# A change to a kernel

A Trainium2 kernel in Tile. Each change is traced through the code before it is run; then its result is given, and at the end why.

## The inputs

From the reference program:

~~~python
D_MODEL = 1024
BATCH = 1
SEQ = 256
DEPTH = 2
N_EVEN = (DEPTH + 1) // 2
N_ODD = DEPTH // 2
D_FF = 2816
EPS = 1e-6
ROPE_THETA = 500000.0
HEAD_DIM = 64
ROT_DIM = HEAD_DIM // 4
Q_BLOCK = 128
NEG = -1e30
BIG = 1e30
LRU_WIDTH = D_MODEL // 2
LRU_BLOCKS = 8
LRU_BLOCK_DIM = LRU_WIDTH // LRU_BLOCKS
CONV_WIDTH = 4
LRU_C = 8.0
MOBA_HEADS = (D_MODEL // 2) // HEAD_DIM
MOBA_WIDTH = MOBA_HEADS * HEAD_DIM
MOBA_BLOCK = 256
MOBA_TOPK = 3
IN0_WIDTH = 2 * LRU_WIDTH + 3 * MOBA_WIDTH
MIX0_WIDTH = LRU_WIDTH + MOBA_WIDTH
NSA_HEADS = D_MODEL // HEAD_DIM
NSA_KV_GROUPS = 2
NSA_HPG = NSA_HEADS // NSA_KV_GROUPS
CMP_LEN = 32
CMP_STRIDE = 16
SEL_BLOCK = 64
SEL_TOPK = 16
WINDOW = 512
CMP_HIDDEN = 128
NSA_QD = NSA_HEADS * HEAD_DIM
NSA_KVD = NSA_KV_GROUPS * HEAD_DIM
IN1_WIDTH = NSA_QD + 6 * NSA_KVD + 3 * NSA_HEADS
MIX1_WIDTH = NSA_QD
kernel_name = "hybrid_lru_moba_nsa_macaron_adaln"
_drawn_inputs = setup_inputs
def setup_inputs(seed: int = 0) -> dict:
    key = jax.random.key(seed)
    ks = jax.random.split(key, 24)
    f32 = jnp.float32
    D = D_MODEL
    def nrm(k, shape, s):
        return s * jax.random.normal(k, shape, f32)
    a8 = jax.random.uniform(ks[14], (N_EVEN, LRU_WIDTH), f32, 0.9, 0.999)
    sig = a8 ** (1.0 / LRU_C)
    return {
        "x": nrm(ks[0], (BATCH, SEQ, D), 1.0),
        "c": nrm(ks[1], (BATCH, D), 1.0),
        "mod_w": nrm(ks[2], (DEPTH, D, 9 * D), 0.5 * D ** -0.5),
        "mod_b": nrm(ks[3], (DEPTH, 9 * D), 0.02),
        "norm_g": 1.0 + nrm(ks[4], (DEPTH, 3, D), 0.05),
        "ffn_w1": nrm(ks[5], (DEPTH, 2, D, 2 * D_FF), D ** -0.5),
        "ffn_w2": nrm(ks[6], (DEPTH, 2, D_FF, D), D_FF ** -0.5),
        "mix0_in_w": nrm(ks[7], (N_EVEN, D, IN0_WIDTH), D ** -0.5),
        "lru_conv_w": nrm(ks[8], (N_EVEN, CONV_WIDTH, LRU_WIDTH), CONV_WIDTH ** -0.5),
        "lru_conv_b": nrm(ks[9], (N_EVEN, LRU_WIDTH), 0.02),
        "lru_wa": nrm(ks[10], (N_EVEN, LRU_BLOCKS, LRU_BLOCK_DIM, LRU_BLOCK_DIM), LRU_BLOCK_DIM ** -0.5),
        "lru_ba": nrm(ks[11], (N_EVEN, LRU_BLOCKS, LRU_BLOCK_DIM), 0.02),
        "lru_wx": nrm(ks[12], (N_EVEN, LRU_BLOCKS, LRU_BLOCK_DIM, LRU_BLOCK_DIM), LRU_BLOCK_DIM ** -0.5),
        "lru_bx": nrm(ks[13], (N_EVEN, LRU_BLOCKS, LRU_BLOCK_DIM), 0.02),
        "lru_lambda": jnp.log(sig) - jnp.log1p(-sig),
        "mix0_out_w": nrm(ks[15], (N_EVEN, MIX0_WIDTH, D), MIX0_WIDTH ** -0.5),
        "mix1_in_w": nrm(ks[16], (N_ODD, D, IN1_WIDTH), D ** -0.5),
        "cmp_pos": nrm(ks[17], (N_ODD, 2, CMP_LEN, HEAD_DIM), 0.1),
        "cmp_w1": nrm(ks[18], (N_ODD, 2, CMP_LEN * HEAD_DIM, CMP_HIDDEN), (CMP_LEN * HEAD_DIM) ** -0.5),
        "cmp_w2": nrm(ks[19], (N_ODD, 2, CMP_HIDDEN, HEAD_DIM), CMP_HIDDEN ** -0.5),
        "mix1_out_w": nrm(ks[20], (N_ODD, MIX1_WIDTH, D), MIX1_WIDTH ** -0.5),
        "final_norm_g": 1.0 + nrm(ks[21], (D,), 0.05),
    }
def setup_inputs(seed=0):
    import zlib
    import numpy as np
    out = dict(_drawn_inputs(seed))
    spreads = {}
    factors = {'norm_g': 2.819, 'lru_conv_b': 4.719, 'lru_ba': 8.0, 'lru_bx': 8.0, 'cmp_pos': 7.337}
    for name, (base, spread) in spreads.items():
        noise = np.random.default_rng([zlib.crc32(name.encode()), seed]).standard_normal(out[name].shape)
        drawn = base * np.exp(spread * noise) if base else spread * noise
        out[name] = __import__('jax').numpy.asarray(drawn.astype(out[name].dtype))
    for name, factor in factors.items():
        out[name] = (out[name] * factor).astype(out[name].dtype)
    return out
~~~

## The kernel

This version passes the check below. Parts that the changes do not touch are left out, as marked.

~~~python
from contextlib import ExitStack
import numpy as np
import concourse.bass as bass
import concourse.tile as tile
from concourse import mybir
from concourse._compat import with_exitstack
F32 = mybir.dt.float32
F32R = mybir.dt.float32r
BF16 = mybir.dt.bfloat16
ACTF = mybir.ActivationFunctionType
ALU = mybir.AluOpType
AX = mybir.AxisListType
P = 128
D = 1024
KD = 8
S = 256
# ... lines 17 to 19 left out
RAW_BUFS = 7
SPL_BUFS = 8
CST = dict(ident=(0, 128), tri=(128, 256), rot=(384, 128), ropec=(512, 256), ropes=(768, 256),
           cmask=(1024, 32), valid=(1056, 2), vsel=(1058, 512))
# ... lines 24 to 27 left out
def ffn_order(head):
# ... lines 29 to 31 left out
    for j in range(head - 2):
        seq.append(("o", j))
# ... lines 34 to 36 left out
class Stream:
    def __init__(self, nc, pool, junk, cond, wst, mst, modraw, items, on_pool):
# ... lines 39 to 41 left out
        self.items = items
        self.dma_ptr = 0
        self.ptr = 0
        self.raw = {}
        self.split = {}
        self.n_split = 0
        self.n_free = 0
        self.done_m = set()
# ... lines 50 to 56 stand in the diff
            self.raw[self.dma_ptr] = t
            self.dma_ptr += 1
# ... lines 59 to 68 stand in the diff
        if self.age == 3:
# ... lines 70 to 75 stand in the diff
                return False
            raw = self.raw.pop(self.ptr)
            h = self.pool.tile([P, 1024], F32R, tag="wh", name="wh", bufs=SPL_BUFS)
            l = self.pool.tile([P, 1024], F32R, tag="wl", name="wl", bufs=SPL_BUFS)
            nc.scalar.activation(out=h, in_=raw, func=ACTF.Copy)
            eng = nc.gpsimd if i in self.on_pool else nc.vector
            eng.tensor_tensor(out=l, in0=raw, in1=h.bitcast(F32), op=ALU.subtract)
            self.split[i] = (h, l)
            self.n_split += 1
# ... lines 85 to 91 stand in the diff
            nc.vector.scalar_tensor_tensor(
                out=self.junk, in0=raw, scalar=1.0, in1=self.cond, op0=ALU.mult, op1=ALU.mult,
                accum_out=self.modraw[i // 8][:, i % 8:i % 8 + 1])
            self.done_m.add(i)
        self.ptr += 1
        self.issue()
        return True
    def bg(self, n=1000):
        while n > 0 and self.step():
            n -= 1
    def fill(self, ahead):
        while self.n_split - self.n_free < ahead and self.step():
            pass
    def need(self, i):
        while i not in self.split:
            assert self.step(), "stream blocked"
# ... lines 108 to 114 stand in the diff
    def free(self, i):
        assert i == self.n_free
        del self.split[i]
        self.n_free += 1
@with_exitstack
def hybrid_trunk_kernel(ctx: ExitStack, tc: tile.TileContext, xT, c, wst, mst, prm_d, cst_d, wab_d, cw1_d, cw2_d,
                        outT, n0, n1):
    nc = tc.nc
    V, A, PE, G = nc.vector, nc.scalar, nc.tensor, nc.gpsimd
# ... lines 124 to 133 stand in the diff
        return accp.tile([P, 512], F32, tag="ob", name="ob")
    def mm(out, lhsT, rhs, start, stop=False):
        PE.matmul(out, lhsT, rhs, start=start, stop=stop, skip_group_check=True)
    def mm3(out, a, b, start, stop=False):
        mm(out, a[0], b[0], start)
        mm(out, a[0], b[1], False)
        mm(out, a[1], b[0], False, stop)
    def split(h, l, src):
        A.activation(out=h, in_=src, func=ACTF.Copy)
        V.tensor_tensor(out=l, in0=src, in1=h.bitcast(F32), op=ALU.subtract)
    def at(w, k):
        return w[0][:, k * P:(k + 1) * P], w[1][:, k * P:(k + 1) * P]
    ctx.enter_context(tc.manual_schedule())
    cond = const.tile([P, D], F32, name="cond")
# ... lines 148 to 150 left out
    x = const.tile([P, KD, S], F32, name="x")
    cst = const.tile([P, NCST], F32, name="cst")
    def C(name):
        o, n = CST[name]
        return cst[:, o:o + n]
# ... lines 156 to 158 left out
    junk = const.tile([P, D], BF16, name="junk")
    modraw = [const.tile([P, 8], F32, name=f"modraw{i}") for i in range(18)]
    modv = [const.tile([P, 8], F32, name=f"modv{i}") for i in range(18)]
    HH = const.tile([P, KD, S + 2], F32R, name="HH")
    HL = const.tile([P, KD, S + 2], F32R, name="HL")
# ... lines 164 to 171 left out
    def hk(k, w=S):
        return HH[:, k, 0:w], HL[:, k, 0:w]
    def preload(func):
        A.activation(out=dummy, in_=epst, func=func)
    nf0, nf = len(ffn_order(4)), len(ffn_order(2))
    base = {}
    off = 0
    for name, n in (("f00", nf0), ("m0", n0), ("f01", nf), ("f10", nf), ("m1", n1), ("f11", nf)):
        base[name] = off
        off += n
    def weave(w0, nw, ms, lead, pool_every=0):
        out, mi = [], 0
        for q in range(nw):
            out.append(("w", w0 + q))
            want = 0 if q < lead else -(-len(ms) * (q + 1 - lead) // (nw - lead - 8))
            while mi < min(want, len(ms)):
# ... lines 188 to 204 stand in the diff
        on_pool |= set([base[name] + 6, base[name] + 7] + list(range(base[name] + 10, base[name] + n - 8, 3)))
    st = Stream(nc, wp, junk, cond, wst, mst, modraw, items, on_pool)
    st.issue(2)
    nc.sync.dma_start(out=x, in_=xT)
    nc.sync.dma_start(out=cst[:, 0:P], in_=cst_d[:, 0:P])
    st.issue()
    nc.sync.dma_start(out=cst[:, P:NCST], in_=cst_d[:, P:NCST])
    ident = C("ident")
    tri = C("tri")
# ... lines 214 to 216 left out
    def softplus():
        lam = PR("lam")
        al, y, z, z2, po, mx = [sp_t[:, i] for i in range(6)]
        V.tensor_scalar(out=mx, in0=lam, scalar1=-1.0, scalar2=0.0, op0=ALU.mult, op1=ALU.max)
        V.scalar_tensor_tensor(out=al, in0=lam, scalar=-1.0, in1=lam, op0=ALU.mult, op1=ALU.min)
        A.activation(out=y, in_=al, func=ACTF.Exp)
        V.tensor_scalar(out=z, in0=y, scalar1=2.0, scalar2=None, op0=ALU.add)
        V.reciprocal(out=z, in_=z)
        V.tensor_tensor(out=z, in0=z, in1=y, op=ALU.mult)
        V.tensor_tensor(out=z2, in0=z, in1=z, op=ALU.mult)
        V.tensor_scalar(out=po, in0=z2, scalar1=1.0 / 19.0, scalar2=1.0 / 17.0, op0=ALU.mult, op1=ALU.add)
        for n in (15, 13, 11, 9, 7, 5, 3, 1):
            V.tensor_tensor(out=po, in0=po, in1=z2, op=ALU.mult)
            V.tensor_scalar(out=po, in0=po, scalar1=1.0 / n, scalar2=None, op0=ALU.add)
        V.tensor_tensor(out=po, in0=po, in1=z, op=ALU.mult)
        V.scalar_tensor_tensor(out=po, in0=po, scalar=2.0, in1=mx, op0=ALU.mult, op1=ALU.add)
        V.tensor_scalar(out=sp8, in0=po, scalar1=8.0, scalar2=None, op0=ALU.mult)
        V.tensor_scalar(out=nsp8, in0=po, scalar1=-8.0, scalar2=None, op0=ALU.mult)
    softplus()
    made = set()
    def mod_chunk(n):
        if n not in made:
            made.add(n)
            st.need_m(8 * n + 7)
            V.tensor_tensor(out=modv[n], in0=modraw[n], in1=PR("mb")[:, 8 * n:8 * n + 8], op=ALU.add)
        return modv[n]
    def gain(l, i, k0=0, k1=KD):
# ... lines 244 to 246 left out
    def params(l, i):
        if (l, i) not in cache:
            a = const.tile([P, 8], F32, name=f"amp{l}{i}")
            V.scalar_tensor_tensor(out=a, in0=mod_chunk(9 * l + 3 * i + 1), scalar=1.0, in1=gain(l, i),
                                   op0=ALU.add, op1=ALU.mult)
# ... lines 252 to 262 left out
    class Stats:
        def __init__(self):
            self.s = tmp.tile([P, 2 * S], F32, tag="sqs", name="sqs", bufs=1)
            self.sq = []
        def add(self, b):
            sq = tmp.tile([P, 2 * S], F32, tag="sq", name="sq", bufs=3)
            A.activation(out=sq, in_=x[:, 2 * b:2 * b + 2].rearrange("p k t -> p (k t)"), func=ACTF.Square)
            self.sq.append(sq)
            if b == 1 or b == 2:
                G.tensor_tensor(out=self.s, in0=self.sq[0] if b == 1 else self.s, in1=sq, op=ALU.add)
        def sums(self):
            self.bank = ob()
            parts = [f[:, o:o + S] for f in (self.s, self.sq[3]) for o in (0, S)]
            for n, f in enumerate(parts):
                for t in range(2):
                    mm(self.bank[:, t:t + 1], f[:, t * P:(t + 1) * P], ones[:, 0:1], n == 0 and t == 0, n == 3)
            rt = tmp.tile([P, 2], F32, tag="rt", name="rt")
            A.activation(out=rt, in_=self.bank[:, 0:2], func=ACTF.Sqrt, scale=1.0 / D, bias=epst)
            rs = tmp.tile([P, 2], F32, tag="rs", name="rs")
            V.reciprocal(out=rs, in_=rt)
            self.dg = tmp.tile([P, S], F32, tag="dg", name="dg", bufs=1)
# ... lines 284 to 286 left out
        def bcast(self):
            mm(self.bank[:, S:2 * S], ones, self.dg, False, True)
            rbs = tmp.tile([P, S], F32, tag="rbs", name="rbs", bufs=1)
            A.activation(out=rbs, in_=self.bank[:, S:2 * S], func=ACTF.Copy)
            return rbs
    def update(d, accs, gate):
# ... lines 293 to 299 stand in the diff
        banks = []
        ws = []
        def group(k):
            for q in range(4):
                mm3(banks[q][:, 0:S + 2], at(ws[q], k), hk(k, S + 2), k == 0, k == KD - 1)
# ... lines 305 to 307 left out
        for b in range(4):
            steps[b]()
            for d in (2 * b, 2 * b + 1):
                update(d, accs, gate)
                A.activation(out=HH[:, d, 0:S], in_=x[:, d], func=ACTF.Identity, scale=amp[:, d:d + 1])
# ... lines 313 to 320 stand in the diff
        for _ in range(4):
            banks.append(ps())
        for k in range(4):
            group(k)
# ... lines 325 to 330 left out
        for i in pieces:
            st.free(i)
        return banks, rbs
    def make_h(ks, rbs, amp, shift, between=None, fills=()):
        ts = {}
        def low(k):
            V.scalar_tensor_tensor(out=HL[:, k, 0:S], in0=ts.pop(k), scalar=shift[:, k:k + 1],
                                   in1=HH[:, k, 0:S].bitcast(F32), op0=ALU.add, op1=ALU.subtract)
        for k in ks:
            t = ts[k] = tmp.tile([P, S], F32, tag="t", name="t", bufs=3)
# ... lines 341 to 344 left out
            if k in fills:
                st.bg(1)
        if between is not None:
            between()
        low(ks[-1])
    def ffn(name, l, i, prev):
        p0 = base[name]
        head = 4 if prev is None else 2
        idx = {key: p0 + q for q, key in enumerate(ffn_order(head))}
        fp = tc.tile_pool(name=f"ffn{name}", bufs=4)
        pool = fp.__enter__() if prev is None else None
        accs = [None] * 4
        gs = {}
        def finish(j, sa, in1):
            g = pool.tile([P, S], F32, tag="g", name="g", bufs=2)
# ... lines 360 to 381 left out
        if prev is None:
# ... lines 383 to 394 left out
            for k in range(KD):
# ... lines 396 to 403 left out
                more = range(ready_q, min(8, 2 * k + 2))
# ... lines 405 to 423 left out
        else:
# ... lines 425 to 429 left out
            for j in range(2):
                ba, bb = banks[2 * j], banks[2 * j + 1]
                ta = pool.tile([P, S], F32, tag="ta", name="ta", bufs=2)
                tb = pool.tile([P, S], F32, tag="tb", name="tb", bufs=2)
                sab = pool.tile([P, 2], F32, tag="sab", name="sab", bufs=2)
# ... lines 435 to 438 left out
                s = pool.tile([P, S], F32, tag="s", name="s", bufs=2)
                A.activation(out=s, in_=ta, func=ACTF.Silu, bias=sab[:, 0:1])
                finish(j, s, lambda g, s: V.scalar_tensor_tensor(out=g, in0=tb, scalar=sab[:, 1:2], in1=s,
                                                                 op0=ALU.add, op1=ALU.mult))
        for j in range(head, NFF):
            if prev is not None and j == head:
                bank = ob()
                for k in range(KD):
                    for half in range(2):
                        w1(j, half, k, bank)
                for h in "ab":
                    st.free(idx[h, j])
            else:
                bank = ps()
                for half in range(2):
                    for k in range(KD):
                        w1(j, half, k, bank)
                    st.free(idx["ab"[half], j])
            evac(j, bank)
            o_all(j - 2)
            if j < NFF - 1:
                st.bg()
            elif name != "f11":
                st.need(base[name] + len(idx) + 5)
            if j == NFF - 3:
                gate = gate_of(l, i)
                if (l, i) != (1, 2):
                    params(l + i // 2, (i + 1) % 3)
        o_all(NFF - 2)
        def step(b):
            o_tile(NFF - 1, 2 * b)
            o_tile(NFF - 1, 2 * b + 1)
# ... lines 471 to 477 stand in the diff
        def scores(t):
            jb = jobs[t]
            s = ps()
            q, k = jb["q"], jb["k"]
            mm(s[:, 0:P], q[:, 0:P], k[:, 0:P], True, True)
            mm(s[:, P:3 * P], q[:, P:2 * P], k[:, 0:2 * P], False, True)
            nm = ap.tile([P, 2], F32, tag="nm", name="nm", bufs=3)
            p = ap.tile([P, 3 * P], F32, tag="p", name="p", bufs=4)
            for o, w, c in ((0, P, 0), (P, 2 * P, 1)):
                V.tensor_tensor_reduce(p[:, o:o + w], s[:, o:o + w], tri[:, 2 * P - w:2 * P], -1.0, 3.0e38,
                                       ALU.add, ALU.min, nm[:, c:c + 1])
            sm = ap.tile([P, 2], F32, tag="sm", name="sm", bufs=3)
# ... lines 490 to 495 left out
        def norm(t):
            nm, p, sm = state[t]
            V.reciprocal(out=sm, in_=sm)
            if jobs[t]["gate"] is not None:
                V.tensor_tensor(out=sm, in0=sm, in1=jobs[t]["gate"], op=ALU.mult)
# ... lines 501 to 503 left out
        def trans(t):
            nm, p, sm = state.pop(t)
            pt = ps()
            for b in range(3):
                PE.transpose(pt[:, b * P:(b + 1) * P], p[:, b * P:(b + 1) * P], ident)
            th = ap.tile([P, 3 * P], F32, tag="pt", name="pt", bufs=3)
            A.activation(out=th, in_=pt[:, 0:3 * P], func=ACTF.Copy)
            state[t] = th
        def pv(t):
            th = state.pop(t)
            jb = jobs[t]
            y = jb["y"]()
            mm(y[:, 0:S], jb["v"](0), th[:, 0:2 * P], jb["first"])
            mm(y[:, P:S], jb["v"](1), th[:, 2 * P:3 * P], False, jb["last"])
# ... lines 518 to 531 left out
    def rope(z, ap):
        rp = ob()
        mm(rp[:, 0:S], C("rot"), z, True, True)
        t1 = ap.tile([P, S], F32, tag="rp1", name="rp1", bufs=2)
        t2 = ap.tile([P, S], F32, tag="rp2", name="rp2", bufs=2)
        V.tensor_tensor(out=t1, in0=z, in1=C("ropec"), op=ALU.mult)
        V.tensor_tensor(out=t2, in0=rp[:, 0:S], in1=C("ropes"), op=ALU.mult)
        V.tensor_tensor(out=t1, in0=t1, in1=t2, op=ALU.add)
        return t1
    def proj(idx, out, between=()):
        w = st.need(idx)
        for k in range(KD):
            mm3(out, at(w, k), hk(k), k == 0, k == KD - 1)
            if k < len(between):
                between[k]()
        st.free(idx)
    def proj2(i0, i1, o0, o1):
        w = [st.need(i0), st.need(i1)]
        for k in range(KD):
            for o, wq in zip((o0, o1), w):
                mm3(o, at(wq, k), hk(k), k == 0, k == KD - 1)
        st.free(i0)
        st.free(i1)
    class OutProj:
        def __init__(self, p0, pool):
            self.p0 = p0
            self.yh = pool.tile([P, KD, S], F32R, name="yh", bufs=1)
# ... lines 559 to 592 stand in the diff
        qb, rbs = transition(prev, amp, shift, [p0 + q for q in range(4)])
        make_h(range(KD), rbs, amp, shift, fills=(1, 3))
        mp_ = tc.tile_pool(name="m0", bufs=1)
        mp = mp_.__enter__()
        op = OutProj(p0 + 20, mp)
# ... lines 598 to 600 left out
        with tc.tile_pool(name="lru", bufs=1) as lp:
# ... lines 602 to 611 left out
            def drain(budget):
                while side and budget > 0:
                    cost, f = side.pop(0)
# ... lines 615 to 629 left out
            def q_done(t):
                V.tensor_scalar(out=qf[0][:, t], in0=aa[:, t], scalar1=sb[:, t:t + 1], scalar2=0.125, op0=ALU.add,
# ... lines 632 to 684 left out
            side.append((0, lambda: preload(ACTF.Gelu_apprx_tanh)))
            vb = [ps(), ps()]
            for q in range(4):
                wh, wl = st.need(p0 + 12 + q)
                for kk in range(2):
                    k = 2 * q + kk
                    sl = slice(kk * 512, kk * 512 + 512)
                    for t in range(2):
                        ts = slice(t * P, (t + 1) * P)
                        mm(vb[t], HH[:, k, ts], wh[:, sl], k == 0)
                        mm(vb[t], HH[:, k, ts], wl[:, sl], False)
                        mm(vb[t], HL[:, k, ts], wh[:, sl], False, k == KD - 1)
                st.free(p0 + 12 + q)
                st.fill(6)
# ... lines 699 to 707 left out
            for t in range(4):
                b = oa()
                proj(p0 + 16 + t, b[:, 0:S])
                A.activation(out=th[:, t], in_=b[:, 0:S], func=ACTF.Gelu_apprx_tanh)
                V.tensor_tensor(out=aa[:, t], in0=rg[:, t], in1=th[:, t], op=ALU.mult)
                st.fill(6)
            preload(ACTF.Exp)
            for t in range(0, 4, 2):
                split(op.yh[:, t:t + 2], op.yl[:, t:t + 2], aa[:, t:t + 2])
        ap_ = tc.tile_pool(name="att0", bufs=2)
        ap = ap_.__enter__()
        jobs = []
        cur = {}
        for hd in range(8):
            i, e = hd // 2, hd % 2
# ... lines 723 to 729 stand in the diff
                split(op.yh[:, 4 + i], op.yl[:, 4 + i], b[:, 0:S])
                op.ready(4 + i)
            jobs.append(dict(q=qf[0][rows, i], k=qf[1][rows, i],
                             v=lambda kt, i=i, e=e: vp[:, kt, i, 64 * e:64 * e + P],
                             y=ytile, first=e == 0, last=e == 1, gate=None, done=done if e == 1 else None))
# ... lines 735 to 747 stand in the diff
            op.step(b)
# ... lines 749 to 755 stand in the diff
        banks, rbs = transition(prev, amp, shift, [p0 + q for q in range(4)])
        make_h(range(KD), rbs, amp, shift, fills=(1, 3))
        mp_ = tc.tile_pool(name="m1", bufs=1)
        mp = mp_.__enter__()
# ... lines 760 to 763 left out
        gts = mp.tile([P, 2, 48], F32, name="gts")
        kbd = mp.tile([P, 32], F32, name="kbd")
        G.memset(kbd, 0.0)
        vb4 = mp.tile([P, 4, P], F32, name="vb4")
        pc = [mp.tile([P, 2 * P], F32, name=f"pc{w}") for w in range(2)]
        cw2 = mp.tile([P, 2, P], F32, name="cw2")
        zk = mp.tile([P, S], F32, name="zk")
        zq = [mp.tile([P, S], F32, name=f"zq{w}") for w in range(2)]
        hid = [mp.tile([P, 2, 16], F32, name=f"hid{w}") for w in range(2)]
        for w in range(2):
# ... lines 774 to 785 stand in the diff
            m = cp.tile([P, 4, S], F32, name="m")
            sb = cp.tile([P, 4], F32, name="sb")
            kc = cp.tile([P, 2, S], F32, name="kc")
            b0, b1 = oa(), oa()
            proj2(p0 + 4, p0 + 5, b0[:, 0:S], b1[:, 0:S])
            for q in range(4):
                V.tensor_tensor(out=m[:, q], in0=banks[q][:, 0:S], in1=rbs, op=ALU.mult)
                V.tensor_copy(out=sb[:, q:q + 1], in_=banks[q][:, S:S + 1])
                A.activation(out=kc[:, q] if q < 2 else kf[:, q - 2], in_=m[:, q], func=ACTF.Identity,
                             bias=sb[:, q:q + 1])
            xx = []
            for w in range(2):
                t = cp.tile([P, 2, S], F32, name=f"xx{w}")
                for half in range(2):
                    for g in range(2):
                        nc.sync.dma_start(out=t[64 * half:64 * half + 64, g], in_=kc[64 * g:64 * g + 64, w])
                xx.append(t)
# ... lines 803 to 806 left out
            do_q(0, b0[:, 0:S])
            do_q(1, b1[:, 0:S])
            vb = [ps(), ps()]
            for q in range(3):
                wh, wl = st.need(p0 + 6 + q)
                for k in range(3 * q, min(3 * q + 3, KD)):
                    sl = slice((k - 3 * q) * 304, (k - 3 * q) * 304 + 304)
                    for t in range(2):
                        ts = slice(t * P, (t + 1) * P)
                        o = vb[t][:, 0:304]
                        mm(o, HH[:, k, ts], wh[:, sl], k == 0)
                        mm(o, HH[:, k, ts], wl[:, sl], False)
                        mm(o, HL[:, k, ts], wh[:, sl], False, k == KD - 1)
                st.free(p0 + 6 + q)
                st.fill(6)
            for t in range(2):
                A.activation(out=gts[:, t], in_=vb[t][:, 256:304], func=ACTF.Sigmoid)
# ... lines 824 to 828 left out
            for w in range(2):
                t = cp.tile([P, 16, 2, 15], F32, name=f"x2{w}")
                pos = PR("pos")[:, 16 * w:16 * w + 16]
                for half in range(2):
                    rows = slice(64 * half, 64 * half + 64)
                    a = xx[w][rows]
                    for g in range(2):
                        src = bass.AP(tensor=a.tensor, offset=a.offset + g * S + half,
                                      ap=[list(a.ap[0]), [2, 16], [16, 15]])
# ... lines 838 to 846 stand in the diff
                for n in (2 * q, 2 * q + 1):
# ... lines 848 to 855 stand in the diff
        ap_ = tc.tile_pool(name="att1", bufs=2)
        ap = ap_.__enter__()
        def unrope_q(w):
            zr = rope(zq[w], ap)
            for i in range(4):
                for e in range(2):
                    r = 16 * (2 * i + e)
                    nc.sync.dma_start(out=qf[w][64 * e:64 * e + 16, i], in_=zr[r:r + 16])
        scb = {}
# ... lines 865 to 871 stand in the diff
        def cmp_soft(w):
            sc = ap.tile([P, 2, 8, 16], F32, tag="sc", name="sc", bufs=2)
            sc16 = sc.rearrange("p t h c -> p (t h) c")
            cm = C("cmask").rearrange("p (t c) -> p t c", t=2)
            V.tensor_tensor(out=sc, in0=scb[w][:, 0:2 * P].rearrange("p (t h c) -> p t h c", t=2, h=8),
                            in1=cm.unsqueeze(2).to_broadcast([P, 2, 8, 16]), op=ALU.add)
            nmx = ap.tile([P, 16], F32, tag="cnm", name="cnm", bufs=2)
            V.tensor_reduce(out=nmx, in_=sc16, axis=AX.X, op=ALU.max)
            V.tensor_tensor(out=sc16, in0=sc16, in1=nmx.unsqueeze(2).to_broadcast([P, 16, 16]), op=ALU.subtract)
            A.activation(out=sc, in_=sc, func=ACTF.Exp)
            sm = ap.tile([P, 16], F32, tag="csm", name="csm", bufs=2)
            V.tensor_reduce(out=sm, in_=sc16, axis=AX.X, op=ALU.add)
            V.reciprocal(out=sm, in_=sm)
            for t in range(2):
                v = sm[:, 8 * t:8 * t + 8].rearrange("p (i g) -> p i g", g=2)
                gt = gts[:, t].rearrange("p (g i c) -> p i g c", g=2, c=3)[:, 4 * w:4 * w + 4, :, 0]
                V.tensor_tensor(out=v, in0=v, in1=gt, op=ALU.mult)
            V.tensor_scalar(out=sm[:, 0:8], in0=sm[:, 0:8], scalar1=C("valid")[:, 0:1], scalar2=None, op0=ALU.mult)
            V.tensor_tensor(out=sc16, in0=sc16, in1=sm.unsqueeze(2).to_broadcast([P, 16, 16]), op=ALU.mult)
            return sc
        def cmp_trans(w, sc):
            pt = ps()
            scf = sc.rearrange("p t h c -> p (t h c)")
            for t in range(2):
# ... lines 896 to 903 stand in the diff
            rows, cols = slice(64 * g, 64 * g + 64), slice(16 * g, 16 * g + 16)
# ... lines 905 to 934 stand in the diff
        for i in range(8):
            for g in range(2):
                for br in range(2):
                    rows = slice(64 * g, 64 * g + 64)
# ... lines 939 to 965 stand in the diff
            op.step(b)
# ... lines 967 to 979 stand in the diff
        steps[b]()
        for d in (2 * b, 2 * b + 1):
            update(d, accs, gate)
        sts.add(b)
    sts.sums()
    rbs = sts.bcast()
    for k in range(KD):
        o = tmp.tile([P, S], F32, tag="t", name="t", bufs=3)
        V.scalar_tensor_tensor(out=o, in0=x[:, k], scalar=PR("fg")[:, k:k + 1], in1=rbs, op0=ALU.mult, op1=ALU.mult)
        nc.sync.dma_start(out=outT[k], in_=o)
def _cols(w):
    n = w.shape[1] // P
    return w.reshape(KD, P, n, P).transpose(2, 1, 0, 3).reshape(n, P, KD * P)
def _ffn_pieces(w1, w2, head):
    ab = _cols(w1)
    o = w2.reshape(NFF, P, D)
    pick = {"a": ab[:NFF], "b": ab[NFF:], "o": o}
    return [pick[kind][j] for kind, j in ffn_order(head)]
def _percol(v):
    return v.reshape(-1, P).T
def _constants():
    cst = np.zeros((P, NCST), np.float32)
    def put(name, a):
        o, n = CST[name]
        cst[:, o:o + n] = a.reshape(P, n)
# ... lines 1005 to 1027 left out
    put("vsel", vs)
    return cst
def _layout(i):
    f = {k: np.asarray(v) for k, v in i.items()}
    m0 = f["mix0_in_w"][0]
# ... lines 1033 to 1039 stand in the diff
    tok = np.concatenate([vs, vw, gl], axis=1).reshape(KD, P, 304)
    tp = np.zeros((3, P, 1024), np.float32)
    for n in range(3):
        t = tok[3 * n:3 * n + 3]
# ... lines 1044 to 1050 stand in the diff
    prm = np.zeros((P, NPRM), np.float32)
    def put(name, a):
        o, n = PRM[name]
        prm[:, o:o + n] = a.reshape(P, n)
    put("ng", _percol(f["norm_g"]))
    put("fg", _percol(f["final_norm_g"]))
    put("mb", _percol(f["mod_b"]))
    put("cw", f["lru_conv_w"][0].reshape(4, 4, P).transpose(2, 1, 0))
# ... lines 1059 to 1062 left out
    put("pos", f["cmp_pos"][0].reshape(2, 16, 2, 64).transpose(2, 3, 0, 1))
# ... lines 1064 to 1068 left out
    cw1 = f["cmp_w1"][0].reshape(2, 16, P, P).transpose(2, 0, 1, 3)
    cw2 = np.concatenate([f["cmp_w2"][0]] * 2, axis=2).transpose(1, 0, 2)
    arrays = dict(
        xT=f["x"][0].T.reshape(KD, P, S).transpose(1, 0, 2),
        c=f["c"].reshape(D),
        wst=np.stack(pieces),
        mst=f["mod_w"].transpose(0, 2, 1).reshape(2 * 72, P, D),
        prm=prm, cst=_constants(), wab=wab, cw1=cw1, cw2=cw2)
    return {k: np.ascontiguousarray(v) for k, v in arrays.items()}, len(p_m0), len(p_m1)
def kernel(**inputs):
    import concourse.bacc as _bacc
    from concourse.bass_utils import run_bass_kernel_spmd as _run
    arrays, n0, n1 = _layout(inputs)
    nc = _bacc.Bacc("TRN2", target_bir_lowering=False, num_devices=1)
    args = [nc.dram_tensor(k, a.shape, mybir.dt.from_np(a.dtype), kind="ExternalInput").ap()
            for k, a in arrays.items()]
    args.append(nc.dram_tensor("outT", (KD, P, S), F32, kind="ExternalOutput").ap())
    with tile.TileContext(nc) as tc:
        hybrid_trunk_kernel(tc, *args, n0, n1)
    r = _run(nc, [arrays], core_ids=[0])
    o = np.asarray(r.results[0]["outT"])
    return np.ascontiguousarray(o.reshape(D, S).T).reshape(1, S, D)
~~~

## The check

Each version is built for the chip and then run in the instruction-level simulator with its race detector on. The run must end, and the outputs must be finite and agree with the reference within bounds. A version can fail by a data race, a semaphore race, a deadlock, NaN or inf, wrong values, a read of memory that it has not written, or a refusal by the build. The simulator fills memory that was never written with NaN and refuses most reads of bytes that still belong to an earlier tile. Tile gives a tile its slot at its first write; tiles of one tag take their slots in the order in which the code first writes them, while other ready work may be reordered; a deadlock over slots is found when the kernel is built.

## Change 1, to the kernel above

~~~diff
--- before.py
+++ after.py
@@ -50,7 +50,8 @@
         self.pend = []
         self.age = 0
     def issue(self, n=1000):
-        while n > 0 and self.dma_ptr < len(self.items) and self.dma_ptr - self.ptr < RAW_BUFS:
+        first = self.pend[0][2] if self.pend else self.ptr
+        while n > 0 and self.dma_ptr < len(self.items) and self.dma_ptr - first < RAW_BUFS:
             kind, i = self.items[self.dma_ptr]
             t = self.pool.tile([P, 1024], F32, tag="raw", name="raw", bufs=RAW_BUFS)
             self.nc.sync.dma_start(out=t, in_=(self.wst if kind == "w" else self.mst)[i])
@@ -59,10 +60,11 @@
             n -= 1
     def flush(self):
         while self.pend:
-            i, raw = self.pend.pop(0)
+            i, raw, _ = self.pend.pop(0)
             self.nc.scalar.activation(out=raw, in_=raw, func=ACTF.Copy,
                                       accum_out=self.modraw[i // 8][:, i % 8:i % 8 + 1])
             self.done_m.add(i)
+        self.issue()
     def step(self):
         nc = self.nc
         self.age += 1
@@ -70,6 +72,8 @@
             self.flush()
         if self.ptr >= len(self.items):
             return False
+        if self.ptr not in self.raw:
+            self.flush()
         kind, i = self.items[self.ptr]
         if kind == "w":
             if self.n_split - self.n_free >= SPL_BUFS:
@@ -85,7 +89,7 @@
         elif kind == "p":
             raw = self.raw.pop(self.ptr)
             nc.gpsimd.tensor_tensor(out=raw, in0=raw, in1=self.cond, op=ALU.mult)
-            self.pend.append((i, raw))
+            self.pend.append((i, raw, self.ptr))
             self.age = 0
         else:
             raw = self.raw.pop(self.ptr)
@@ -108,7 +112,7 @@
         return self.split[i]
     def need_m(self, i):
         while i not in self.done_m:
-            if any(i == p for p, _ in self.pend):
+            if any(i == p[0] for p in self.pend):
                 self.flush()
             else:
                 assert self.step(), "stream blocked"
@@ -124,10 +128,20 @@
     const = ctx.enter_context(tc.tile_pool(name="const", bufs=1))
     wp = ctx.enter_context(tc.tile_pool(name="wp", bufs=1))
     tmp = ctx.enter_context(tc.tile_pool(name="tmp", bufs=2))
-    psp = ctx.enter_context(tc.tile_pool(name="psp", bufs=4, space=bass.MemoryType.PSUM))
     accp = ctx.enter_context(tc.tile_pool(name="accp", bufs=2, space=bass.MemoryType.PSUM))
+    banks4 = ExitStack()
+    ctx.callback(banks4.close)
+    psq = {}
+    def banks_for(name, n, n_y):
+        banks4.close()
+        psq["ps"] = banks4.enter_context(tc.tile_pool(name=name, bufs=n, space=bass.MemoryType.PSUM))
+        if n_y:
+            psq["y"] = banks4.enter_context(tc.tile_pool(name=name + "y", bufs=n_y, space=bass.MemoryType.PSUM))
+    banks_for("psp", 4, 0)
     def ps():
-        return psp.tile([P, 512], F32, tag="ps", name="ps")
+        return psq["ps"].tile([P, 512], F32, tag="ps", name="ps")
+    def ybank():
+        return psq["y"].tile([P, 512], F32, tag="y", name="y")
     def oa():
         return accp.tile([P, 512], F32, tag="oa", name="oa")
     def ob():
@@ -188,17 +202,24 @@
                 out.append(("p" if pool_every and mi % pool_every == 0 else "m", ms[mi]))
                 mi += 1
         return out
+    def spread(w0, ms, kinds):
+        out, n = [], len(ms)
+        for q in range(8):
+            out.append(("w", w0 + q))
+            out += [(kinds[i % len(kinds)], ms[i]) for i in range(n * q // 8, n * (q + 1) // 8)]
+        return out
     items = []
     for k in range(KD):
         items += [("m", 8 + k), ("m", k)]
         if k < 4:
             items += [("w", 2 * k), ("w", 2 * k + 1)]
     items += weave(8, nf0 - 8, list(range(16, 52)), 10, 4)
-    items += [("w", base["m0"] + q) for q in range(n0 - 2)] + [("p", i) for i in range(52, 64)]
-    items += [("w", base["m0"] + q) for q in range(n0 - 2, n0)]
+    items += [("w", base["m0"] + q) for q in range(n0 - 8)]
+    items += spread(base["m0"] + n0 - 8, range(52, 64), "p")
     items += weave(base["f01"], nf, list(range(64, 104)), 8)
-    items += weave(base["f10"], nf, list(range(104, 136)), 8)
-    items += [("w", base["m1"] + q) for q in range(n1)]
+    items += weave(base["f10"], nf, list(range(104, 112)), 8)
+    items += [("w", base["m1"] + q) for q in range(n1 - 8)]
+    items += spread(base["m1"] + n1 - 8, range(112, 136), "pm")
     items += weave(base["f11"], nf, list(range(136, 144)), 8)
     on_pool = set(range(8))
     for name, n in (("m0", n0), ("m1", n1)):
@@ -293,7 +314,7 @@
         V.scalar_tensor_tensor(out=x[:, d], in0=accs[d // 2][:, d % 2 * S:d % 2 * S + S], scalar=gate[:, d:d + 1],
                                in1=x[:, d], op0=ALU.mult, op1=ALU.add)
     def transition(prev, amp, shift, pieces):
-        steps, accs, gate, slow = prev
+        steps, accs, gate = prev
         split(HH[:, :, S], HL[:, :, S], shift)
         preload(ACTF.Sqrt)
         sts = Stats()
@@ -313,8 +334,6 @@
                 if d >= 1:
                     low(d - 1)
             sts.add(b)
-            if b < 3 and slow:
-                st.fill(SPL_BUFS)
         low(KD - 1)
         for i in pieces:
             ws.append(st.need(i))
@@ -471,7 +490,7 @@
             if b == 3:
                 st.free(idx["o", NFF - 1])
                 fp.__exit__(None, None, None)
-        return [lambda b=b: step(b) for b in range(4)], accs, gate, False
+        return [lambda b=b: step(b) for b in range(4)], accs, gate
     def attention(jobs, ap, filler):
         n = len(jobs)
         state = {}
@@ -559,34 +578,25 @@
             self.yl = pool.tile([P, KD, S], F32R, name="yl", bufs=1)
             self.accs = [None] * 4
             self.todo = []
-            self.late = []
-            self.seen = set()
-        def one(self, d, k):
+        def one(self, k, d):
             b = d // 2
             if self.accs[b] is None:
-                self.accs[b] = (oa, oa, ps, ob)[b]()
-            mm3(self.accs[b][:, d % 2 * S:d % 2 * S + S], at(st.need(self.p0 + d), k),
-                (self.yh[:, k], self.yl[:, k]), b not in self.seen, k == KD - 1)
-            self.seen.add(b)
+                self.accs[b] = oa() if b < 2 else ob()
+            mm3(self.accs[b][:, d % 2 * S:d % 2 * S + S], at(st.need(self.p0 + k), d),
+                (self.yh[:, k], self.yl[:, k]), k == 0 and d % 2 == 0, k == KD - 1)
+            if d == KD - 1:
+                st.free(self.p0 + k)
         def ready(self, k):
-            self.todo += [(d, k) for d in range(4)]
-            self.late += [(d, k) for d in (4, 5)]
+            self.todo += [(k, d) for d in range(KD)]
         def some(self, n):
-            while n > 0 and self.todo and self.todo[0][1] != KD - 1:
+            while n > 0 and self.todo and self.todo[0][0] != KD - 1:
                 self.one(*self.todo.pop(0))
-                n -= 1
-        def more(self, n):
-            while n > 0 and self.late and self.late[0][1] != KD - 1:
-                self.one(*self.late.pop(0))
                 n -= 1
         def step(self, b):
             if b == 0:
                 self.some(100)
             for d in (2 * b, 2 * b + 1):
-                for k in range(KD):
-                    if (d, k) in self.todo + self.late or d > 5:
-                        self.one(d, k)
-                st.free(self.p0 + d)
+                self.one(KD - 1, d)
     def mixer0(prev):
         amp, shift = params(0, 1)
         p0 = base["m0"]
@@ -723,7 +733,7 @@
             rows = slice(64 * e, 64 * e + 64)
             def ytile(i=i, e=e):
                 if e == 0:
-                    cur[i] = ob()
+                    cur[i] = ybank()
                 return cur[i]
             def done(i=i):
                 b = cur.pop(i)
@@ -735,13 +745,13 @@
         for k in range(4):
             op.ready(k)
         def filler(t):
-            op.some(3)
-            if t >= 8:
-                op.more(4)
             st.flush()
+            op.some(5 if t < 8 else 8)
             st.fill(6)
             st.bg(1)
+        banks_for("att0", 3, 1)
         attention(jobs, ap, filler)
+        st.flush()
         gate = gate_of(0, 1)
         params(0, 2)
         def step(b):
@@ -749,7 +759,8 @@
             if b == 3:
                 ap_.__exit__(None, None, None)
                 mp_.__exit__(None, None, None)
-        return [lambda b=b: step(b) for b in range(4)], op.accs, gate, True
+                banks_for("psp", 4, 0)
+        return [lambda b=b: step(b) for b in range(4)], op.accs, gate
     def mixer1(prev):
         amp, shift = params(1, 1)
         p0 = base["m1"]
@@ -774,12 +785,13 @@
             G.memset(hid[w], 0.0)
         G.memset(zk[64:128], 0.0)
         nc.sync.dma_start(out=cw2, in_=cw2_d)
-        def do_q(i, b):
+        def do_q(i, b, fill=True):
             A.activation(out=qf[i // 4][:, i % 4], in_=b, func=ACTF.Copy, scale=0.125)
             for e in range(2):
                 r = 16 * (2 * (i % 4) + e)
                 nc.sync.dma_start(out=zq[i // 4][r:r + 16], in_=qf[i // 4][64 * e:64 * e + 16, i % 4])
-            st.fill(6)
+            if fill:
+                st.fill(6)
         with tc.tile_pool(name="cmp", bufs=1) as cp:
             cw1 = cp.tile([P, 2, 16, P], F32, name="cw1")
             nc.sync.dma_start(out=cw1, in_=cw1_d)
@@ -838,9 +850,6 @@
                         V.tensor_tensor(out=t[rows, :, g, :], in0=src,
                                         in1=pos[rows].unsqueeze(2).to_broadcast([64, 16, 15]), op=ALU.add)
                 x2.append(t)
-            b = oa()
-            proj(p0 + 9, b[:, 0:S])
-            do_q(2, b[:, 0:S])
             hb = ps()
             def hidden(w, q):
                 o = hb[:, 32 * w:32 * w + 32].rearrange("p (g c) -> p g c", g=2)[:, :, 0:15]
@@ -848,8 +857,8 @@
                     mm(o, cw1[:, w, n], x2[w][:, n], w == 0 and n == 0, n == 15)
             for w in range(2):
                 b = oa()
-                proj(p0 + 10 + w, b[:, 0:S], [lambda w=w, q=q: hidden(w, q) for q in range(8)])
-                do_q(3 + w, b[:, 0:S])
+                proj(p0 + 9 + w, b[:, 0:S], [lambda w=w, q=q: hidden(w, q) for q in range(8)])
+                do_q(2 + w, b[:, 0:S])
                 o = hb[:, 32 * w:32 * w + 32].rearrange("p (g c) -> p g c", g=2)[:, :, 0:15]
                 A.activation(out=hid[w][:, :, 0:15], in_=o, func=ACTF.Gelu_apprx_tanh)
             preload(ACTF.Exp)
@@ -865,7 +874,7 @@
         def cmp_scores(i):
             w = i // 4
             if i % 4 == 0:
-                scb[w] = ps()
+                scb[w] = ob()
             for t in range(2):
                 c = t * P + 32 * (i % 4)
                 mm(scb[w][:, c:c + 32], qf[w][:, i % 4, t * P:(t + 1) * P], kbd, i % 4 == 0 and t == 0, i % 4 == 3)
@@ -896,8 +905,8 @@
                 PE.transpose(pt[:, t * P:t * P + P], scf[:, t * P:t * P + P], ident)
             A.activation(out=pc[w], in_=pt[:, 0:2 * P], func=ACTF.Copy)
         b = oa()
-        proj(p0 + 12, b[:, 0:S])
-        do_q(5, b[:, 0:S])
+        proj(p0 + 11, b[:, 0:S])
+        do_q(4, b[:, 0:S])
         bk = ps()
         mm(bk[:, 0:32], cw2[:, 0], hid[0].rearrange("p g c -> p (g c)"), True, True)
         for g in range(2):
@@ -905,30 +914,41 @@
             A.activation(out=kbd[rows, cols], in_=bk[rows, cols], func=ACTF.Copy)
         hid4 = ap.tile([P, 4, 32], F32, name="hid4", bufs=1)
         V.tensor_copy(out=hid4, in_=hid[1].rearrange("p g c -> p (g c)").unsqueeze(1).to_broadcast([P, 4, 32]))
-        bv = ps()
-        mm(bv[:, 0:P], hid4.rearrange("p a c -> p (a c)"), cw2[:, 1], True, True)
-        V.tensor_tensor(out=vb4, in0=bv[:, 0:P].unsqueeze(1).to_broadcast([P, 4, P]),
-                        in1=C("vsel").rearrange("p (a d) -> p a d", a=4), op=ALU.mult)
         zr = rope(zk, ap)
         for w in range(2):
             for g in range(2):
                 r = 16 * (2 * w + g)
                 nc.sync.dma_start(out=kf[64 * g:64 * g + 16, w], in_=zr[r:r + 16])
         b = oa()
-        proj(p0 + 13, b[:, 0:S])
-        do_q(6, b[:, 0:S])
+        proj(p0 + 12, b[:, 0:S])
+        do_q(5, b[:, 0:S], False)
         for i in range(4):
             cmp_scores(i)
         unrope_q(0)
         sc0 = cmp_soft(0)
+        st.fill(6)
+        bv = ps()
+        mm(bv[:, 0:P], hid4.rearrange("p a c -> p (a c)"), cw2[:, 1], True, True)
+        V.tensor_tensor(out=vb4, in0=bv[:, 0:P].unsqueeze(1).to_broadcast([P, 4, P]),
+                        in1=C("vsel").rearrange("p (a d) -> p a d", a=4), op=ALU.mult)
         b = oa()
-        proj(p0 + 14, b[:, 0:S])
-        do_q(7, b[:, 0:S])
-        for i in range(4, 8):
-            cmp_scores(i)
-        cmp_trans(0, sc0)
-        unrope_q(1)
-        sc1 = cmp_soft(1)
+        proj(p0 + 13, b[:, 0:S])
+        do_q(6, b[:, 0:S])
+        late = {}
+        def q7(k):
+            if k == 0:
+                late["b"] = oa()
+                late["w"] = st.need(p0 + 14)
+            b = late["b"][:, 0:S]
+            mm3(b, at(late["w"], k), hk(k), k == 0, k == KD - 1)
+            if k == KD - 1:
+                st.free(p0 + 14)
+                do_q(7, b, False)
+        def soft1():
+            late["sc"] = cmp_soft(1)
+        todo = [lambda k=k: q7(k) for k in range(KD)] + [lambda: cmp_trans(0, sc0)]
+        todo += [lambda i=i: cmp_scores(i) for i in range(4, 8)] + [lambda: None] * 6
+        todo += [lambda: unrope_q(1), soft1, lambda: None, lambda: None, lambda: cmp_trans(1, late["sc"])]
         op = OutProj(p0 + 15, ap)
         jobs = []
         cur = {}
@@ -939,27 +959,30 @@
                     first, last = g == 0 and br == 0, g == 1 and br == 1
                     def ytile(i=i, first=first):
                         if first:
-                            y = cur[i] = ob()
-                            mm(y[:, 0:S], vb4[:, i % 4], pc[i // 4], True)
+                            cur[i] = ybank()
                         return cur[i]
                     def done(i=i):
                         b = cur.pop(i)
+                        mm(b[:, 0:S], vb4[:, i % 4], pc[i // 4], False, True)
                         split(op.yh[:, i], op.yl[:, i], b[:, 0:S])
                         op.ready(i)
                     hd = 8 * g + i
                     jobs.append(dict(q=qf[i // 4][rows, i % 4], k=kf[rows, br],
                                      v=lambda kt, br=br, g=g: vp[:, kt, br, 64 * g:64 * g + P],
-                                     y=ytile, first=False, last=last, gate=gts[:, :, 3 * hd + 1 + br],
+                                     y=ytile, first=first, last=False, gate=gts[:, :, 3 * hd + 1 + br],
                                      done=done if last else None))
         def filler(t):
-            if t == 2:
-                cmp_trans(1, sc1)
-            op.some(2)
-            if t >= 32:
-                op.more(4)
+            for _ in range(3):
+                if todo:
+                    todo.pop(0)()
+            st.flush()
+            op.some(2 if t < 32 else 6)
+            st.fill(6)
             if t % 2 == 0:
-                st.fill(6)
+                st.bg(1)
+        banks_for("att1", 3, 1)
         attention(jobs, ap, filler)
+        st.flush()
         gate = gate_of(1, 1)
         params(1, 2)
         def step(b):
@@ -967,13 +990,14 @@
             if b == 3:
                 ap_.__exit__(None, None, None)
                 mp_.__exit__(None, None, None)
-        return [lambda b=b: step(b) for b in range(4)], op.accs, gate, True
+                banks_for("psp", 4, 0)
+        return [lambda b=b: step(b) for b in range(4)], op.accs, gate
     r = ffn("f00", 0, 0, None)
     r = mixer0(r)
     r = ffn("f01", 0, 2, r)
     r = ffn("f10", 1, 0, r)
     r = mixer1(r)
-    steps, accs, gate, _ = ffn("f11", 1, 2, r)
+    steps, accs, gate = ffn("f11", 1, 2, r)
     preload(ACTF.Sqrt)
     sts = Stats()
     for b in range(4):
@@ -1033,7 +1057,7 @@
     xw, gw, qw, kw, vw = np.split(m0, 5, axis=1)
     p_m0 = list(_cols(qw)) + list(_cols(xw)) + list(_cols(kw))
     p_m0 += list(vw.reshape(4, 2, P, 512).transpose(0, 2, 1, 3).reshape(4, P, 1024))
-    p_m0 += list(_cols(gw)) + list(_cols(f["mix0_out_w"][0]))
+    p_m0 += list(_cols(gw)) + list(f["mix0_out_w"][0].reshape(KD, P, D))
     m1 = f["mix1_in_w"][0]
     q, kc, vc, ks, vs, kw, vw, gl = np.split(m1, [1024 + 128 * n for n in range(7)], axis=1)
     q = q.reshape(D, 2, 8, 64).transpose(0, 2, 1, 3).reshape(D, D)
@@ -1044,7 +1068,7 @@
         tp[n, :, :304 * len(t)] = t.transpose(1, 0, 2).reshape(P, -1)
     ow = f["mix1_out_w"][0].reshape(2, 8, 64, D).transpose(1, 0, 2, 3).reshape(D, D)
     qt = list(_cols(q))
-    p_m1 = [_cols(kc)[0], _cols(vc)[0], _cols(ks)[0], _cols(kw)[0]] + qt[:2] + list(tp) + qt[2:] + list(_cols(ow))
+    p_m1 = [_cols(kc)[0], _cols(vc)[0], _cols(ks)[0], _cols(kw)[0]] + qt[:2] + list(tp) + qt[2:] + list(ow.reshape(KD, P, D))
     w1, w2 = f["ffn_w1"], f["ffn_w2"]
     pieces = (_ffn_pieces(w1[0, 0], w2[0, 0], 4) + p_m0 + _ffn_pieces(w1[0, 1], w2[0, 1], 2)
               + _ffn_pieces(w1[1, 0], w2[1, 0], 2) + p_m1 + _ffn_pieces(w1[1, 1], w2[1, 1], 2))
~~~

### Trace

1. The diff, in order.
 - `issue`/`flush`/`step`/`need_m`: `pend` entries gain a stream position; the window for tag `raw` (7 slots) counts from the oldest pending piece; `flush` ends with `issue()`.
 - Pools: `psp` becomes a reopenable PSUM pool made by `banks_for`, above `accp`; `ybank()` is new.
 - `spread` and `items`: modulation rows 52–63 and 112–135 go among the last 8 weights of each mixer; f10's rows shrink to 104–111.
 - `transition`: the `slow` fill goes, and the tuple has three members.
 - `OutProj`: k-outer order, accumulators `oa, oa, ob, ob`, pieces by row block.
 - mixer0: y in `ybank`, new filler, 3+1 banks.
 - mixer1: `scb` to `ob`; q projections shifted by one; q7, late scores and softmax moved into the filler; the compressed-branch matmul moved to `done`.
 - `_layout`: output weights `reshape(KD, P, D)`.

2. Raw window: can `self.raw.pop(self.ptr)` miss? Suppose piece 100 is pending and ptr runs to 107. `self.dma_ptr - first < RAW_BUFS` stops dma_ptr at 107, so raw[107] is absent. `if self.ptr not in self.raw: self.flush()` empties `pend`, then issues with first = ptr = 107, and raw[107] exists. Tiles from `first` on number at most 7, and all older ones have had their last read written already. No DMA waits for a later flush. `need_m` uses `p[0]`, and the flush loop unpacks three; all `pend` users fit.

3. Stream order against `need_m`. mixer0 calls `params(0, 2)`, chunks 6 and 7 by the visible amplitude numbering, so up to row 63. `spread` puts rows 62 and 63 after weight p0+27 (12*7//8 = 10). That split needs p0+27 − n_free < 8, so n_free ≥ p0+20. All pieces before p0+20 are freed before attention, so it is not blocked. mixer1: row 135 follows p0+22; n_free ≥ p0+15 holds once q7 frees p0+14, and the difference is at most 7. `params(1, 1)` in f10 needs rows up to 111, and `range(104, 112)` ends there, inside f10's weave and 14 weights before its end. Chunk 14 (`gate_of(1,1)`) is 112–119 and chunks 15, 16 reach 135, all in m1's spread. No row from 0 to 143 is lost or doubled.

4. PSUM space: `accp` has two tags of 2 bufs, 4 banks. `psp` 4, or att 3 plus y 1, also 4. The total is 8, the number of banks in the Trainium skill's PSUM page. `banks4.close()` pops y, then ps, which lie above `accp`. Live ps tiles at the switches: before att0 the printed `vb` and projections belong to the finished lru stage (its evacuation at lines 699–707 is left out); before att1 `hb`, `bk`, `bv` are evacuated. On return, `step(3)` reopens `psp` before `banks.append(ps())`. The accumulators live in `accp`, so the following `update` reads are untouched.

5. OutProj accumulation. `one(0,0)` starts the bank with start=True. `one(0,1)` uses start=False in the other half. The Trainium skill's PSUM page says first_mm clears bits over the whole 2 KiB bank, and a later write with the bit clear overwrites, so d=1 begins clean. Middle trip k=4, d=5 accumulates; the last, k=7, d=7, carries stop and frees p0+7. Frees go k=0..7, matching `assert i == self.n_free`. `some` halts at k=7 and `step` does all eight d.
 Weights: piece k is rows 128k.. by 1024 columns; `at(w, d)` is [k rows, d columns], the right lhsT for y[k]. Both `_layout` lines changed together.

6. q indices: p0+9, 10 → do_q(2, 3); p0+11 → 4; 12 → 5; 13 → 6; 14 → 7. With qt[:2] at p0+4, 5 this covers 0–7 and frees in order. `hidden` runs 8 × 2 = 16 terms for each w. `cmp_scores(0..3)` precede `unrope_q(0)`, and 4–7 precede `unrope_q(1)`, so scores still read q before its rotary rows are overwritten.

7. Tag `ob`, two slots: can live tiles exceed it? Before attention the order is rope(zk), scb[0], rope(zq0): two live at most. In the filler, todo has 8+1+4+6+5 = 24 entries, three a trip. t=0–2: q7, then cmp_trans(0) as entry 8. t=3: cmp_scores(4) opens scb[1]. t=6: entries 18–20, unrope_q(1) and soft1. t=7: cmp_trans(1). The accumulators also take both `ob` slots, for good. Could accs[2] take one before unrope_q(1), leaving scb[1] and accs[2] live and rope stuck?

8. The first `op.ready(0)` follows pv(3). The order of stages in `attention` (lines 518–531) is left out. The replaced filler's `if t >= 32` with 32 jobs shows trips after the last score, which points to a pipeline lag of at least one. Even with lag 1, ready(0) is at t=4: trip 4 does d=0,1, trip 5 d=2,3, trip 6 runs `todo` first and only then d=4, opening accs[2]. At that point both rope and scb[1] have had their last reads. The padding of six empty entries still fits.

9. Tag `oa`: q7's bank is finished at t=2, and accs[0], accs[1] follow. In att0 the accumulators are the only printed `ob` users, since y left that tag. `Stats.sums` takes `ob` only after `self.sq[3]` exists; that is after b=3's update, so both accumulators have been read. ps with 3: scores and `pt` are each evacuated in short order, and the old mixer also kept one of its four for an accumulator.

10. y in a single slot. i=0 runs jobs 0–3; first=True starts the bank at job 0. `done` adds `mm(b[:, 0:S], vb4..., False, True)`, columns whose bits are set, then `split` reads it. Job 4's first pv waits for those reads, which are written earlier. pc[0] is written at t=2, before done at t≥4; pc[1] at t=7, before job 19's done; vb4 before attention. qf[1]'s rotary rows (t=6) precede job 16. Each operand has its writer ahead of it, and the sum is the same in another order.

11. Pool names `att0` and `psp` now occur more than once; no printed line makes names unique. The forecast is a clean run. The riskiest access is rope's `ob` tile in `unrope_q(1)` against accs[2], closed by `todo.pop(0)()` running ahead of `op.some(2 if t < 32 else 6)` and by the two-a-trip pace. What remains is the unseen pipeline lag and the closing of PSUM pools midway.

Verdict before the run: it passes the check (chance of passing: 83 in 100).

### Result

The version passed the check.

## Why change 1 passed

A near version deadlocked:

~~~text
DeadlockException: Deadlock detected!
Tile raw_3385 (needed by I-3386, InstDMACopy from kernel.py::56) is waiting for a slot of tag 'raw' (without tag= or offset=, a tile's tag is its name) of pool 'wp' (bufs=7); all of that tag's slots are held by raw_3074, raw_3150, raw_3188, raw_3261, raw_3322, raw_3328, raw_3379.
If the tiles on a line above must be live at the same time, raise bufs= for their tag or give some of them another tag.
  line 1106, in kernel: with tile.TileContext(nc) as tc:
~~~

From that version to this one:

~~~diff
--- before.py
+++ after.py
@@ -51,5 +51,6 @@
         self.age = 0
     def issue(self, n=1000):
-        while n > 0 and self.dma_ptr < len(self.items) and self.dma_ptr - self.ptr < RAW_BUFS:
+        first = self.pend[0][2] if self.pend else self.ptr
+        while n > 0 and self.dma_ptr < len(self.items) and self.dma_ptr - first < RAW_BUFS:
             kind, i = self.items[self.dma_ptr]
             t = self.pool.tile([P, 1024], F32, tag="raw", name="raw", bufs=RAW_BUFS)
@@ -60,8 +61,9 @@
     def flush(self):
         while self.pend:
-            i, raw = self.pend.pop(0)
+            i, raw, _ = self.pend.pop(0)
             self.nc.scalar.activation(out=raw, in_=raw, func=ACTF.Copy,
                                       accum_out=self.modraw[i // 8][:, i % 8:i % 8 + 1])
             self.done_m.add(i)
+        self.issue()
     def step(self):
         nc = self.nc
@@ -71,4 +73,6 @@
         if self.ptr >= len(self.items):
             return False
+        if self.ptr not in self.raw:
+            self.flush()
         kind, i = self.items[self.ptr]
         if kind == "w":
@@ -86,5 +90,5 @@
             raw = self.raw.pop(self.ptr)
             nc.gpsimd.tensor_tensor(out=raw, in0=raw, in1=self.cond, op=ALU.mult)
-            self.pend.append((i, raw))
+            self.pend.append((i, raw, self.ptr))
             self.age = 0
         else:
@@ -109,5 +113,5 @@
     def need_m(self, i):
         while i not in self.done_m:
-            if any(i == p for p, _ in self.pend):
+            if any(i == p[0] for p in self.pend):
                 self.flush()
             else:
~~~

Change 1 puts modulation pieces of kind `"p"` between weights, and each one stays in `pend` after its Pool multiply. Its `raw` slot is released only after the `activation` in `flush`. Each `"p"` step also resets `self.age = 0`, so a run of weights and `"p"` pieces can pass without a flush.

The near version counts its window from `self.ptr`. With a piece pending at 100 and `self.ptr` at 101, it issues up to 107: positions 100 to 107 are eight tiles for seven slots. The message fits that: `raw_3385`, written by an `InstDMACopy`, waits while seven `raw` tiles hold every slot. Likely the oldest holder is a pending piece whose flush is written on ScalarE behind a split that needs the waiting load; the message names neither the flush nor the split.

Here `first` is the oldest pending position, so the load for 107 is not written while 100 is pending. If the stream reaches a piece not loaded, `if self.ptr not in self.raw:` flushes, and the closing `self.issue()` loads it. The deciding rule comes from the code and the message: under `tc.manual_schedule()`, with every slot of the tag held, a load must not be written for a slot whose last reader comes later on its engine behind anything that needs that load.

The passing kernel had the `self.ptr` window too. In mixer0 its pieces 52 to 63 stood in one run, taken by `st.bg(1)`, with `st.flush()` each trip.

On a chip. No chip run of this version is shown, and a pass in the simulator leaves that open.

The trace in hindsight. The forecast was right. Step 2 decided it: it ran the window with a piece pending at 100, stopped the loads at 107, and closed the missing entry with the flush and reissue. Step 8 rested on the left-out order inside `attention` and inferred a lag; step 4 took the evacuation of `vb` as done, and said that its lines are left out. The pass settles, for build and simulator, the doubts about `ob` slots, the switched PSUM pools and their repeated names.

To carry over. When a prefetch ring's tiles can outlive the consume pointer through a deferred read, count the window from the oldest tile still to be read, and check that the deferred read is written before anything that needs the next load.
